# A change to a kernel

A Trainium2 kernel in raw Bass. Each change is traced through the code before it is run; then its result is given, and at the end why.

## The inputs

From the reference program:

~~~python
D_MODEL = 1024
BATCH = 1
SEQ = 512
DEPTH = 1
D_MIX = D_MODEL
ATT_HEADS = 8
ATT_HEAD_DIM = 64
ATT_WIDTH = ATT_HEADS * ATT_HEAD_DIM
DILATED_PATTERNS = ((128, 1), (512, 4), (2048, 16))
Q_BLOCK = 128
ROPE_THETA = 10000.0
GLA_HEADS = 4
GLA_KEY_DIM = 64
GLA_VAL_DIM = 128
GLA_KEY_WIDTH = GLA_HEADS * GLA_KEY_DIM
GLA_VAL_WIDTH = GLA_HEADS * GLA_VAL_DIM
GLA_GATE_RANK = 16
GLA_GATE_NORMALIZER = 16.0
GLA_CHUNK = 64
IN_SPLITS = (ATT_WIDTH, ATT_WIDTH, ATT_WIDTH, GLA_KEY_WIDTH, GLA_KEY_WIDTH,
             GLA_VAL_WIDTH, GLA_VAL_WIDTH, GLA_GATE_RANK)
D_IN = sum(IN_SPLITS)
N_EXPERTS = 32
TOP_K = 4
D_FF = D_MODEL
SWIGLU_LIMIT = 7.0
SWIGLU_ALPHA = 1.702
MOE_BLOCK = 128
NORM_EPS = 1e-6
N_MOD = 6
CHUNK = 64
D_MIX_2 = D_MODEL
D_POOL = D_MIX_2 // 2
POOL_WINDOWS = (2, 4, 8, 16)
N_POOL_GROUPS = len(POOL_WINDOWS)
POOL_GROUP = D_POOL // N_POOL_GROUPS
D_RWKV = D_MIX_2 - D_POOL
RWKV_HEAD = 64
N_RWKV_HEADS = D_RWKV // RWKV_HEAD
DECAY_LORA = 64
def setup_inputs(seed=0):
    out = dict(first_inputs(seed))
    for name, value in second_inputs(seed + 1).items():
        if name != "x":
            out[name + "_2"] = value
    return out
def setup_inputs(seed=0):
    import zlib
    import numpy as np
    out = dict(_drawn_inputs(seed))
    spreads = {}
    factors = {'b_gate_up': 6.79,
     'b_down': 8.0,
     'g_post_ffn': 3.218,
     'pool_scale_2': 3.828,
     'a0_2': 3.377,
     'k_k_2': 7.205,
     'k_a_2': 2.739,
     'gn_gain_2': 3.206,
     'gn_bias_2': 7.855}
    for name, (base, spread) in spreads.items():
        noise = np.random.default_rng([zlib.crc32(name.encode()), seed]).standard_normal(out[name].shape)
        drawn = base * np.exp(spread * noise) if base else spread * noise
        out[name] = __import__('jax').numpy.asarray(drawn.astype(out[name].dtype))
    for name, factor in factors.items():
        out[name] = (out[name] * factor).astype(out[name].dtype)
    return out
~~~

## The kernel

This version passes the check below. Parts that the changes do not touch are left out, as marked.

~~~python
from contextlib import ExitStack
import numpy as np
import concourse.bass as bass
from concourse import mybir
F32 = mybir.dt.float32
F32R = mybir.dt.float32r
I32 = mybir.dt.int32
U32 = mybir.dt.uint32
ALU = mybir.AluOpType
ACT = mybir.ActivationFunctionType
AX = mybir.AxisListType
P = 128
S = 512
NT = S // P
D = 1024
KT = D // P
HA, DA = 8, 64
HG, DK, DV = 4, 64, 128
RANK = 16
D_IN = 3 * HA * DA + 2 * HG * DK + 2 * HG * DV + RANK
QA, KA, VA = 0, 512, 1024
QG, KG, VG, RG, LR = 1536, 1792, 2048, 2560, 3072
NE, TOPK = 32, 4
SLOTS = 32
QUARTERS = 4
EXTRA = (S * TOPK) // (SLOTS + 1)
NBLK = NE + EXTRA
PLACES = -(-S // SLOTS)
CODES = NE * PLACES
LINE = 32
ENDS = 2 * P
# ... lines 32 to 38 stand in the diff
AHEAD = 4
PART = CHUNK // QUARTERS
GLU = PART // 2
GN_EPS = 64e-5
EPS = 1e-6
LIMIT, ALPHA = 7.0, 1.702
GLU_MAX = float(ALPHA * LIMIT / (1.0 + np.exp(-ALPHA * LIMIT)))
CH = 64
D_IN2 = 3200
NF2 = D_IN2 // P
LOG_DECAY = float(np.exp(-0.5))
WINDOWS = (2, 4, 8, 16)
MU0, W00, A00, KK0, KA0, RK0, GG0, GB0, PS0 = 0, 13, 17, 21, 25, 29, 33, 37, 41
NCOL = 45
NCOL1 = 4 * KT
BLOCK, ONES, CUM, SUF, BEFORE, CAUSAL = range(6)
IDENT = 6
# ... lines 56 to 112 left out
    pos = np.arange(16)
# ... lines 114 to 117 left out
        self.sem, self.n = sem, 0
# ... lines 119 to 128 left out
        self.sb = lambda n, s, dt=F32, at=None: (at or ctx).enter_context(nc.sbuf_tensor(n, s, dt))
        self.sem = lambda n: ctx.enter_context(nc.semaphore(n))
# ... lines 131 to 139 left out
        def sem(name):
            own.append(self.nc.alloc_semaphore(name))
            return own[-1]
# ... lines 143 to 145 left out
        return self.pp[n // 2][:, (n % 2) * 512:(n % 2) * 512 + 512]
def flat(ap):
    return ap.rearrange("p a b -> p (a b)")
def persistent(k):
    k.ident = k.sb("ident", [P, P])
    k.eps = k.sb("eps", [P, LINE])
    k.dest = k.sb("dest", [P, NT, TOPK], I32)
    k.gates = k.sb("gates", [P, NT, TOPK])
    k.gate_e = k.sb("gate_e", [P, NT, NE])
def routing(k, scope):
    k.top = k.sb("top", [P, NT, 8], at=scope)
    k.onehot = k.sb("onehot", [P, NT, TOPK, NE], at=scope)
    k.slots = k.sb("slots", [P, CODES], I32, at=scope)
    k.lane = k.sb("unit_lane", [P, P], at=scope)
    k.place = k.sb("place", [P, NT, TOPK], at=scope)
    k.inside = k.sb("inside", [P, NT, TOPK], at=scope)
# ... lines 162 to 168 stand in the diff
    nc, d = k.nc, k.d
    k.sq = k.sb("sq", [P, NSQ - 1, P], at=front)
# ... lines 171 to 177 stand in the diff
    scratch = flat(k.x[:])
    by_tile = lambda n: scratch[:, n * NT * KW:(n + 1) * NT * KW].rearrange("p (t n) -> p t n", t=NT)
    la, k.kl, tmp = by_tile(0), by_tile(1), scratch[:, 2 * NT * KW:3 * NT * KW]
    lrT, w_lr = tmp[0:32, 0:S], tmp[0:32, S:S + KW]
    cross = scratch[:, 3 * NT * KW:4 * NT * KW].rearrange("p (a h n) -> p a h n", a=2, n=DA // 2)
    WB = 512
    HEAD = D // WB
    ROWS = 4 * D // WB
    WM = 256
    NIN = D_IN // WM
    WIDE = D_IN - (NIN - 1) * WM
    SLICES = (0, 1, 2, 3, NIN - 1, 6, 7, 8, 9, 4, 5, 10)
    LR_AT, LAST = SLICES.index(NIN - 1), NIN - 1
# ... lines 191 to 197 stand in the diff
        acc = sb("mod_acc", [P, 2, WB])
        gain = sb("gain", [P, D])
        table = sb("rope_table", [P, NT, 2, 2, DA // 2])
        col = sb("col_1", [P, NCOL1])
        ccol = sb("ccol", [P, 3, KT])
        s_col = sb("scale_col", [P, KT])
        b_col = sb("shift_col", [P, KT])
        b_row = (k.slots[0:1, :].bitcast(F32), k.onehot[0:1].rearrange("p t c e -> p (t c e)"))
        sumsq = sb("sumsq", [P, NT])
        rstd = sb("rstd", [P, NT])
        squares = lambda t: normed(t)
        normed = lambda t: k.proj[:, t, D:2 * D]
        turned = lambda q: k.proj[:, q // 2, D_IN - D + q % 2 * S:D_IN - D + (q % 2 + 1) * S]
        silu_c = ccol[:, 1, :]
        c_in = col[:, 0:KT]
        b_shift = lambda half: col[:, KT + 4 * half:KT + 4 * half + 4]
# ... lines 214 to 272 left out
        first = lambda j: SLICES[j] * WM
# ... lines 274 to 288 left out
        def weights(n):
            kind, j, part = items[n]
            if n in (3, 4):
                return k.proj[:, 2 * n - 6:2 * n - 4, 0:2 * WB].rearrange("p t (k n) -> p t k n", k=2)
# ... lines 293 to 297 left out
        def rows_of(n, q):
            return weights(n)[:, q // 2, q % 2, :] if n in (3, 4) else weights(n)[:, q, :]
# ... lines 300 to 303 left out
        with nc.Block() as block:
            @block.sync
            def _(sp):
                sp.dma_start(col[:], d["cols_1"]).then_inc(col_in, 16)
                sp.dma_start(k.x[:], d["x"].rearrange("(t p) n -> p t n", p=P)).then_inc(x_in, 16)
                for n, (kind, j, part) in enumerate(items):
# ... lines 310 to 323 left out
                    if kind == "in":
                        w = w_in[:, :, first(j):first(j) + width(j)]
# ... lines 326 to 328 left out
                    if n in (3, 4):
                        for t in range(2):
                            sp.dma_start(weights(n)[:, t], w[:, 2 * t:2 * t + 2, :]).then_inc(stage_in[place(n)], 16)
                        continue
                    sp.dma_start(weights(n), w).then_inc(stage_in[place(n)], 16)
            @block.scalar
            def _(act):
# ... lines 336 to 349 left out
                def mod_copy(b):
                    act.wait_ge(mod_ps, b + 1)
                    act.activation(flat(k.mod[:])[:, b * WB:(b + 1) * WB], k.bank(0), ACT.Copy
                                   ).then_inc(mod_done, 1)
                def shift_copy(half):
                    act.wait_ge(shift_done, 2 * half + 2)
                    act.activation(b_row[half], k.bank(shift_bank[half])[0:1, :], ACT.Copy
                                   ).then_inc(shift_copied, 1)
                def modulate(half):
# ... lines 359 to 362 left out
                    for q in range(4 * half, 4 * half + 4):
                        act.wait_ge(h_ready, q + 1)
                        act.activation(hT[:, 0, q, :], turned(q), ACT.Copy).then_inc(hT_high, 1)
                def high(j):
# ... lines 367 to 370 left out
                    act.activation(of_slice(w_hi, j), weights(n), ACT.Copy).then_inc(w_high, 1)
                def turned_copy(n):
                    t, part = n // 2, n % 2
                    act.wait_ge(turn_ps, n + 1)
                    act.activation(k.proj[:, t, part * S:(part + 1) * S], k.bank(turn_bank[n]), ACT.Copy
                                   ).then_inc(qkT_ready, 1)
                def decayed_copy(t):
                    act.wait_ge(qkdT_ps, t + 1)
                    act.activation(k.proj[:, t, QG:QG + 2 * KW], k.bank(decayed_bank[t]), ACT.Copy
                                   ).then_inc(qkdT_ready, 1)
                def beside(j, t):
                    if (j, t) == (5, 3):
                        act.wait_ge(lr_ps, 1)
                        act.wait_ge(w_lr_in, 16)
                        act.activation(lrT[0:RANK, :], k.bank(2)[0:RANK, :], ACT.Copy).then_inc(lr_ready, 1)
# ... lines 386 to 422 left out
                for t in range(NT):
                    for half in range(2):
                        act.wait_ge(x_turned, 2 * t + half + 1)
                        out = k.proj[:, 2 * half:2 * half + 2, D_IN - D:].rearrange("p a (b s) -> p a b s", b=2)
                        act.activation(out[:, :, :, t * P:(t + 1) * P],
                                       k.bank(4 + 2 * (t % 2) + half).rearrange("p (a b n) -> p a b n", a=2, b=2),
                                       ACT.Copy).then_inc(xT_ready, 1)
# ... lines 430 to 435 left out
                for j in range(NIN):
                    if 2 <= j < 2 + ROWS:
                        mod_copy(j - 2)
                    for t in range(NT):
                        act.wait_ge(proj_ps, j * NT + t + 1)
                        kind = ACT.Silu if first(j) + WM > RG else ACT.Copy
                        out = k.proj[:, t, first(j):first(j) + width(j)]
                        if width(j) > WM:
                            act.activation(out[:, WM:], k.bank(4 + t)[:, WM:width(j)], ACT.Copy)
# ... lines 445 to 456 left out
            def _(pe):
# ... lines 458 to 486 left out
                def project(j, qs=range(KT)):
# ... lines 488 to 490 left out
                    for t in range(NT):
# ... lines 492 to 494 left out
                        for q in qs:
                            if j == 0 and t == 0:
                                pe.wait_ge(hT_ready, q + 1)
                            for a, b in ((0, hi), (0, lo), (1, hi)):
                                mm = pe.matmul(k.bank(4 + t)[:, 0:w], hT[:, a, q, tt], b[:, q, :],
# ... lines 500 to 504 left out
                def turn(n):
                    t, part = n // 2, n % 2
                    for q in range(4):
                        at = part * S + q * P
                        mm = pe.transpose(k.bank(turn_bank[n])[:, q * P:(q + 1) * P], k.proj[:, t, at:at + P],
                                          k.ident[:])
                    mm.then_inc(turn_ps, 1)
                def turn_decayed(t):
                    for q in range(4):
                        at = QG + q * P
                        mm = pe.transpose(k.bank(decayed_bank[t])[:, q * P:(q + 1) * P], k.proj[:, t, at:at + P],
                                          k.ident[:])
                    mm.then_inc(qkdT_ps, 1)
                def beside(j, t):
                    if (j, t) == (5, 3):
                        for n in range(NT):
                            mm = pe.transpose(k.bank(2)[0:RANK, n * P:(n + 1) * P], k.proj[:, n, LR:LR + RANK],
# ... lines 522 to 611 left out
            def _(dve):
# ... lines 613 to 621 left out
                def products(n, a, first):
                    kind, j, part = items[n]
                    arrived(dve, n)
                    for q in range(KT // 2):
                        w = rows_of(n, q)
                        c = silu_c[:, KT // 2 * part + q:KT // 2 * part + q + 1]
                        for side in range(2):
                            at = slice(side * WB // 2, (side + 1) * WB // 2)
                            if part == 0 and q == 0 and first is None:
                                ins = dve.tensor_scalar(a[:, at], w[:, at], c, None, ALU.mult)
                            else:
                                before = first if part == 0 and q == 0 else a
# ... lines 634 to 651 left out
                def low(j):
                    n = items.index(("in", j, 0))
                    dve.wait_ge(w_high, j + 1)
                    dve.tensor_tensor(of_slice(w_lo, j), weights(n), of_slice(w_hi, j).bitcast(F32), ALU.subtract
# ... lines 656 to 666 left out
                def turned_low(half):
                    for q in range(4 * half, 4 * half + 4):
                        dve.wait_ge(hT_high, q + 1)
                        dve.tensor_tensor(hT[:, 1, q, :], turned(q), hT[:, 0, q, :].bitcast(F32), ALU.subtract
# ... lines 671 to 686 left out
                def rotate(t):
                    dve.wait_ge(proj_done, 3 * NT + t + 1)
                    x = k.proj[:, t, 0:2 * S].rearrange("p (h two n) -> p h two n", two=2, n=DA // 2)
# ... lines 690 to 700 left out
                for j in range(2, NIN):
# ... lines 702 to 720 left out
                    if j == 10:
# ... lines 722 to 726 left out
                        part = k.proj[:, :, QG:QG + KW]
# ... lines 728 to 730 left out
                    if j == 11:
                        rotate(3)
                        part = k.proj[:, :, KG:KG + KW]
# ... lines 734 to 742 left out
def mixers(k, front):
    nc, d = k.nc, k.d
    KW, VW = HG * DK, HG * DV
    NCH = S // CH
    pairs = [(i, m) for i in reversed(range(NT)) for m in range(HA // 2)]
    NP = len(pairs)
    PER = HA // 2
    halves = [slice(0, DA), slice(DA, P)]
    FORM_AT = (0, 3, 7, 11)
    OUT_AT = tuple(n + 1 for n in FORM_AT)
    by_vector = lambda p: pairs[p][0] < NT // 2
    copied = [0, 0]
    copy_of = []
    for p in range(NP):
        copied[by_vector(p)] += 1
        copy_of.append((by_vector(p), copied[by_vector(p)]))
# ... lines 759 to 765 stand in the diff
        sem = k.stage_semaphores(ctx)
        scores = sb("scores", [P, 2, S])
        probs = sb("probs", [P, 2, S])
        probsT = sb("probsT", [P, 2, 2, S])
        negmax = sb("negmax", [P, 2 * NP])
        rowsum = sb("rowsum", [P, 2 * NP])
        inv = sb("inv", [P, 2 * NP])
        att = sb("gla_att", [P, HG, P])
        state = sb("gla_state", [P, NCH, 2, DV])
        square = sb("gla_square", [P, 2, VW])
        g_gla = sb("g_gla", [P, DV])
        zeros = flat(k.catT[:, KT // 2:KT // 2 + 2, :])
        by_pair = lambda ap: ap.rearrange("p (a n) -> p a n", a=PER)
        by_head = lambda ap: ap.rearrange("p (h n) -> p h n", h=HG)
        gain_in = sem("g_gla_in")
        zeros_set = sem("zeros_set")
# ... lines 782 to 798 left out
        o_summed = sem("o_summed")
        o_gated = sem("o_gated")
        def copy_probs(eng, p):
            n = (pairs[p][0] + 1) * P
            eng.wait_ge(probsT_ps, 2 * p + 2)
            if p >= 2:
                eng.wait_ge(pv_done, p - 1)
            out = probsT[:, p % 2, :, 0:n]
            src = k.pp[1][:, :].rearrange("p (a n) -> p a n", a=2)[:, :, 0:n]
            if by_vector(p):
                eng.tensor_copy(out, src).then_inc(probsT_ready[1], 1)
            else:
                eng.activation(out, src, ACT.Copy).then_inc(probsT_ready[0], 1)
        def wait_copied(eng, p):
            own, n = copy_of[p]
            eng.wait_ge(probsT_ready[own], n)
        with nc.Block() as block:
# ... lines 816 to 822 stand in the diff
                sp.wait_ge(zeros_out, 16)
            @block.tensor
            def _(pe):
                def score(p):
                    i, m = pairs[p]
                    n = (i + 1) * P
                    if p:
                        pe.wait_ge(scores_masked, 2 * p)
                    for two in range(2):
                        pe.matmul(k.bank(two)[:, 0:n], k.proj[halves[two], i, QA + m * P:QA + (m + 1) * P],
                                  k.proj[halves[two], 0:i + 1, KA + m * P:KA + (m + 1) * P],
                                  start=True, stop=True).then_inc(scores_ps, 1)
                def turn_probs(p):
                    i, m = pairs[p]
                    if p:
                        wait_copied(pe, p - 1)
                    for two in range(2):
# ... lines 840 to 844 left out
                def values(p):
# ... lines 846 to 849 left out
                    for j in range(i + 1):
                        for two in range(2):
                            h = 2 * m + two
                            mm = pe.matmul(k.bank(4 + p // PER % 2)[halves[two], m * P:(m + 1) * P],
                                           k.proj[:, j, VA + h * DA:VA + (h + 1) * DA],
# ... lines 855 to 869 left out
                def form(t):
# ... lines 871 to 875 left out
                    for h in range(HG):
                        r = halves[h % 2]
                        at = h // 2 * P
                        pe.matmul(k.bank(6 + h % 2)[:, at:at + P], k.proj[r, t, KG + at:KG + at + P],
                                  k.proj[r, t, QG + at:QG + at + P], start=True, stop=True)
                    for h in range(HG):
                        for c in range(2):
                            at = 2 * P + h // 2 * DV
                            mm = pe.matmul(k.bank(6 + c)[halves[h % 2], at:at + DV],
                                           k.kl[halves[c], t, h * DK:(h + 1) * DK],
                                           k.proj[halves[c], t, VG + h * DV:VG + (h + 1) * DV],
                                           start=True, stop=True)
                    mm.then_inc(form_ps, 1)
                def outputs(t):
# ... lines 890 to 892 left out
                    for h in range(HG):
                        pe.matmul(out(h), att[:, h, :], k.proj[:, t, VG + h * DV:VG + (h + 1) * DV],
                                  start=(h < 2), stop=True, skip_group_check=True)
                    for h in range(HG):
                        r = halves[h % 2]
                        for c in range(2):
                            at = QG + h // 2 * P + c * CH
                            mm = pe.matmul(out(h)[halves[c], :], k.proj[r, t, at:at + CH],
# ... lines 901 to 915 left out
            def _(act):
# ... lines 917 to 931 left out
                def copy_inverse(g):
                    i = pairs[g * PER][0]
                    act.wait_ge(inv_ps, g + 1)
                    act.activation(k.catT[:, 0:PER, i * P:(i + 1) * P], by_pair(k.bank(6)), ACT.Copy
# ... lines 936 to 947 left out
            def _(dve):
# ... lines 949 to 969 left out
                def gate_gain(t):
                    r = by_head(k.proj[:, t, RG:RG + VW])
# ... lines 972 to 993 left out
                def gate(t):
# ... lines 995 to 997 left out
                    dve.tensor_tensor(split(k.cat[:, t, :]), o, split(k.proj[:, t, RG:RG + VW]), ALU.mult
# ... lines 999 to 1029 left out
def stage_router(k, front):
    nc, d = k.nc, k.d
    with ExitStack() as ctx:
        sb = lambda n, s, dt=F32: k.sb(n, s, dt, at=ctx)
        sem = k.stage_semaphores(ctx)
# ... lines 1035 to 1069 left out
        y_ps = sem("y_ps")
# ... lines 1071 to 1077 left out
        h2T_ready = sem("h2T_ready")
        logits_ps = sem("logits_ps")
        chosen_ready = sem("chosen_ready")
        rank_ps = sem("rank_ps")
        total_ps = sem("total_ps")
        onehots_ready = sem("onehots_ready")
        slots_ps = sem("slots_ps")
        plan_ready = sem("plan_ready")
        plan_ps = sem("plan_ps")
        rank_bank = lambda t: k.bank((1, 3)[t % 2])
        total_bank = k.bank(4)
        with nc.Block() as block:
            @block.sync
            def _(sp):
                sp.dma_start(k.x[:], d["x"].rearrange("(t p) n -> p t n", p=P)).then_inc(x_in, 16)
                sp.dma_start(w_router[:], d["router_w"].rearrange("(k p) n -> p k n", p=P)).then_inc(const_in, 16)
                sp.dma_start(b_router[:], row(d["router_b"][0:1, :])).then_inc(const_in, 16)
# ... lines 1095 to 1103 stand in the diff
                    sp.dma_start(d["h2"][t * P:(t + 1) * P, :], h2[:, t, :]).then_inc(h2_out, 16)
                sp.wait_ge(h2_out, 16 * NT)
                sp.wait_ge(gate2_out, 16)
                sp.wait_ge(x_out, 16 * NT)
            @block.tensor
            def _(pe):
                ident = k.ident[:]
                ones_sq = k.sq[:, ONES, :]
                def turn_cat(t):
                    pe.wait_ge(cat_ready, t + 1)
                    if t >= 2:
                        pe.wait_ge(catT_ready, t - 1)
                    for q in range(KT // 2):
                        mm = pe.transpose(k.bank(t % 2)[:, q * P:(q + 1) * P], k.cat[:, t, q * P:(q + 1) * P], ident)
                    mm.then_inc(cat_ps, 1)
                def project(t, half, parts=(0, 1)):
                    if t >= 2 and half == 0:
# ... lines 1121 to 1123 left out
                    for n in parts:
                        for q in range(half * KT // 2, (half + 1) * KT // 2):
                            mm = pe.matmul(k.pp[1 + t % 2][:, n * 512:(n + 1) * 512],
                                           turned[:, q, t * P:(t + 1) * P],
                                           k.w_out[:, q, n * 512:(n + 1) * 512],
                                           start=(q == 0), stop=(q == KT - 1))
                    if half and parts[-1] == 1:
                        mm.then_inc(y_ps, 1)
# ... lines 1132 to 1163 left out
                pe.wait_ge(k.w_out_in, 16)
# ... lines 1165 to 1207 left out
            def _(act):
# ... lines 1209 to 1211 left out
                def evac(bank0, ps, ready, t):
                    for part in range(2):
                        act.wait_ge(ps, 2 * t + part + 1)
                        act.activation(turned[:, 4 * part:4 * part + 4, t * P:(t + 1) * P],
                                       k.bank(bank0 + part).rearrange("p (a b) -> p a b", b=P),
                                       ACT.Copy).then_inc(ready, 1)
                def y_norm(t):
                    act.wait_ge(y_ps, t + 1)
# ... lines 1220 to 1229 left out
                def cat_copy(t):
                    act.wait_ge(cat_ps, t + 1)
                    act.activation(turned[:, KT // 2:, t * P:(t + 1) * P],
                                   k.bank(t % 2).rearrange("p (a b) -> p a b", b=P), ACT.Copy).then_inc(catT_ready, 1)
# ... lines 1234 to 1338 left out
                dve.tensor_scalar(unit_lane[:], insides, col[:, 0:1], None, ALU.is_equal)
                chain(dve.tensor_scalar(col[:, 3:4], col[:, 3:4], float(PLACES - 1), None, ALU.min))
                dve.scalar_tensor_tensor(col[:, 1:2], col[:, 0:1], float(PLACES), col[:, 3:4], ALU.mult, ALU.add
                                         ).then_inc(plan_ready, 1)
                dve.tensor_scalar(k.table[:, ENDS:ENDS + NE], cnt[0:1, 1, :], -1.0, None, ALU.add)
                dve.tensor_copy(k.table[:, TABLE - 1:TABLE], cnt[0:1, 1, NE - 1:NE])
                dve.tensor_scalar(k.table[:, TABLE - 2:TABLE - 1], cnt[0:1, 1, NE - 1:NE], -1.0, None, ALU.add)
                dve.wait_ge(slots_ps, NT)
                dve.tensor_scalar(k.slots[:], k.bank(2)[:, 0:CODES], float(QUARTERS), token[:, NT:NT + 1], ALU.mult,
                                  ALU.add)
                dve.wait_ge(plan_ps, 1)
                dve.tensor_copy(k.lane[:], k.bank(5)[:, 2 * P:3 * P])
                dve.tensor_copy(k.table[:, 0:2 * P], k.bank(5)[0:1, 0:2 * P])
BY_DVE = slice(0, 2 * PART)
BY_ACT = slice(2 * PART, 3 * PART)
def stage_experts(k):
    nc, d = k.nc, k.d
    with ExitStack() as ctx:
        sb = lambda n, s, dt=F32: k.sb(n, s, dt, at=ctx)
        sem = k.stage_semaphores(ctx)
        staging = sb("staging", [P, STAGED * CHUNK])
        ring = sb("ring", [P, RING, CHUNK - PART])
        bias = sb("bias", [P, 2, PART], F32R)
        quarter = sb("quarter", [P, P])
        pick = sb("pick", [P, P], F32R)
        slot = sb("slot", [P, LINE], I32)
        landing = sb("rows_landing", [P, D // QUARTERS])
        rows = sb("rows", [P, D // QUARTERS])
        rowsT = sb("rowsT", [P, 2, P])
        lin = k.bank(1)[:, 0:GLU]
        glu = sb("glu", [P, GLU])
        hT = sb("hiddenT", [P, 2, P])
        y = sb("y_rows", [P, D // QUARTERS])
        leaving = sb("rows_leaving", [P, D // QUARTERS])
        gsum = sb("gsum", [P, LINE])
        raw_bias = ring[:, RING - 1, 0:PART]
        hidden = glu
        raw_in = k.raw_in
        bias_in = sem("bias_in")
        bias_set = sem("bias_set")
# ... lines 1379 to 1388 left out
        rows_free = sem("rows_free")
        rows_moved = sem("rows_moved")
        rows_ps = sem("rows_ps")
        rowsT_ready = sem("rowsT_ready")
        chunk_in = sem("chunk_in")
        dve_filled = sem("dve_filled")
        act_filled = sem("act_filled")
        chunk_done = sem("chunk_done")
        lin_ready = sem("lin_ready")
        glu_ready = sem("glu_ready")
        hidden_ready = sem("hidden_ready")
        turned_ps = sem("hidden_turned_ps")
        hT_ready = sem("hiddenT_ready")
        y_read = sem("expert_y_read")
        y_due = sem("expert_y_due")
        y_free = sem("expert_y_free")
# ... lines 1405 to 1411 stand in the diff
            return eng.value_load(k.table[0:1, TABLE - 1:TABLE], min_val=NE, max_val=NBLK)
        def expert_on(eng, i):
            return eng.value_load(k.table[0:1, bass.ds(i, 1)], min_val=0, max_val=NE - 1)
        def after(eng, sem, n):
# ... lines 1416 to 1427 stand in the diff
        def store_of(n):
            return d["expert_rows"][bass.ds(n, SLOTS), :].rearrange("r (c n) -> c r n", c=QUARTERS)
        with nc.Block() as block:
            @block.sync
            def _(sp):
                up = lambda e, q: d["w_gate_up"][(e * KT + q) * P:(e * KT + q + 1) * P, :]
                down = lambda e, m: d["w_down"][(e * 4 + m) * P:(e * 4 + m + 1) * P, :]
                def free(c, last):
                    if c < KT:
                        sp.wait_ge(chunk_done, last * CHUNKS + (c + 1))
                    else:
                        sp.wait_ge(chunk_done, last * CHUNKS + (CHUNKS + c + 1))
                def arrived(m):
                    sp.wait_ge(raw_in[m % STAGED], 16 * (m // STAGED + 1))
                    sp.sem_inc(chunk_in, 1)
                for c in range(QUARTERS):
# ... lines 1444 to 1446 left out
                for m in range(EARLY - AHEAD):
                    arrived(m)
                for m in range(EARLY, NE * CHUNKS):
                    e, c = m // CHUNKS, m % CHUNKS
                    old = m - STAGED
# ... lines 1452 to 1456 left out
                    sp.dma_start(staging[:, m % STAGED * CHUNK:(m % STAGED + 1) * CHUNK],
                                 up(e, c) if c < KT else down(e, c - KT)).then_inc(raw_in[m % STAGED], 16)
# ... lines 1459 to 1513 left out
            def _(pe):
# ... lines 1515 to 1522 left out
                def add_bias(i):
                    pe.wait_ge(pick_ready, i + 1)
                    first = not (isinstance(i, int) and i == 0)
                    if first:
                        pe.wait_ge(lin_ready, i)
                        pe.wait_ge(glu_ready, i)
                    for part in range(2):
                        mm = pe.matmul(k.bank(0), pick[:], bias[:, part, :], start=first and part == 0,
                                       stop=not first and part == 1, skip_group_check=True)
                    mm.then_inc(pick_used, 1)
                def up(i, e, qs=range(KT)):
                    first = isinstance(i, int) and i == 0
                    for q in qs:
# ... lines 1536 to 1539 left out
                        for c in range(QUARTERS):
                            w = ring[:, q % RING, (c - 1) * PART:c * PART] if c else staged(i, e, q, 0, PART)
                            mm = pe.matmul(k.bank(0)[c * SLOTS:(c + 1) * SLOTS, :], rowsT[:, q % 2, row], w,
                                           start=first and q == 0, stop=not first and q == KT - 1,
                                           skip_group_check=True)
                        mm.then_inc(chunk_done, 1)
# ... lines 1546 to 1551 left out
                def down(n, i, e):
                    for m in range(4):
                        if m == 0:
                            pe.wait_ge(hT_ready, n + 1)
                            after(pe, y_read, n)
                        filled(pe, i, KT + m)
                        for b in range(2):
                            for c in range(QUARTERS):
                                w = (ring[:, (KT + m) % RING, (c - 1) * PART + b * GLU:(c - 1) * PART + (b + 1) * GLU] if c
                                     else staged(i, e, KT + m, b * GLU, GLU))
                                mm = pe.matmul(k.bank(4)[c * SLOTS:(c + 1) * SLOTS, 0:GLU],
                                               hT[:, b, m * SLOTS:(m + 1) * SLOTS], w,
                                               start=(m == 0 and b == 0), stop=(m == 3 and b == 1))
                        mm.then_inc(chunk_done, 1)
                turn_rows(0, y)
                up(0, 0, range(0, KT // 2))
                turn_rows(1)
                up(0, 0, range(KT // 2, KT))
                pe.wait_ge(bias_ready, 1)
# ... lines 1571 to 1577 stand in the diff
                with pe.Fori(1, units) as i:
                    up(i, expert_on(pe, i))
                    down(i - 1, i, expert_on(pe, i - 1))
                    turn_hidden(i)
                    turn_rows(i + 2)
                    add_bias(i + 1)
                end = pe.value_load(k.table[0:1, TABLE - 2:TABLE - 1], min_val=NE - 1, max_val=NBLK - 1)
                pe.wait_ge(chunk_done, units * CHUNKS)
                pe.sem_inc(chunk_done, KT)
                down(end, units, NE - 1)
            @block.scalar
            def _(act):
                units = units_on(act)
                def fill(i, e, pos):
                    act.wait_ge(chunk_in, e * CHUNKS + (pos + 1))
                    after(act, chunk_done, i * CHUNKS + (pos - RING + 1))
                    act.activation(ring[:, pos % RING, BY_ACT], staged(i, e, pos, 3 * PART, PART), ACT.Copy
                                   ).then_inc(act_filled, 1)
# ... lines 1596 to 1598 left out
                    act.activation(glu[:], k.bank(0)[:, 0:GLU], ACT.Silu, scale=ALPHA).then_inc(glu_ready, 1)
                def hidden_turned(i):
                    act.wait_ge(turned_ps, i + 1)
                    act.wait_ge(chunk_done, i * CHUNKS + CHUNKS)
                    act.activation(hT[:].rearrange("p b n -> p (b n)"), k.bank(2)[:, 0:2 * P], ACT.Copy,
                                   scale=1.0 / ALPHA).then_inc(hT_ready, 1)
                def rows_turned(i, done):
                    act.wait_ge(rows_ps, i + 1)
                    after(act, chunk_done, done)
                    act.activation(rowsT[:].rearrange("p b n -> p (b n)"), k.bank(6)[:, 0:2 * P], ACT.Copy
                                   ).then_inc(rowsT_ready, 1)
                def read_y(n, done):
                    act.wait_ge(chunk_done, done)
                    act.wait_ge(y_free, n + 1)
                    act.activation(y[:], k.bank(4)[:, 0:GLU], ACT.Copy).then_inc(y_read, 1)
                rows_turned(0, 0)
                for pos in range(RING - 1):
# ... lines 1616 to 1633 stand in the diff
                hidden_turned(0)
                with act.Fori(1, units) as i:
                    e = expert_on(act, i)
                    for pos in range(AHEAD_FILLED, KT):
                        fill(i, e, pos)
                    e_before = expert_on(act, i - 1)
                    for pos in range(KT, CHUNKS):
                        fill(i, e_before, pos)
                    gate(i)
                    rows_turned(i + 1, i * CHUNKS + KT)
                    e_next = expert_on(act, i + 1)
                    for pos in range(AHEAD_FILLED):
                        fill(i + 1, e_next, pos)
                    read_y(i - 1, i * CHUNKS + CHUNKS)
                    hidden_turned(i)
                act.wait_ge(act_filled, units * CHUNKS + AHEAD_FILLED)
                act.sem_inc(act_filled, KT - AHEAD_FILLED)
                for pos in range(KT, CHUNKS):
                    fill(units, NE - 1, pos)
# ... lines 1653 to 1657 left out
            def _(dve):
                chain = k.dve_chain.on(dve)
                units = units_on(dve)
                def fill(i, e, pos):
                    dve.wait_ge(chunk_in, e * CHUNKS + (pos + 1))
                    after(dve, chunk_done, i * CHUNKS + (pos - RING + 1))
                    dve.tensor_copy(ring[:, pos % RING, BY_DVE], staged(i, e, pos, PART, 2 * PART)
                                    ).then_inc(dve_filled, 1)
                def linear(i):
                    dve.wait_ge(chunk_done, i * CHUNKS + KT)
                    if isinstance(i, int):
# ... lines 1669 to 1673 left out
                def finish_hidden(i):
                    dve.wait_ge(glu_ready, i + 1)
                    dve.wait_ge(lin_ready, i + 1)
                    dve.scalar_tensor_tensor(hidden[:], glu[:], GLU_MAX, lin, ALU.min, ALU.mult
                                             ).then_inc(hidden_ready, 1)
                def pick_expert(i):
                    after(dve, pick_used, i)
                    dve.tensor_scalar(pick[:], quarter[:], k.lane[:, bass.ds(i, 1)], None, ALU.mult
                                      ).then_inc(pick_ready, 1)
                for pos in range(RING - 1):
                    fill(0, 0, pos)
                dve.wait_ge(bias_in, 64)
                dve.tensor_scalar(raw_bias[:, GLU:], raw_bias[:, GLU:], 1.0, None, ALU.add).then_inc(bias_set, 1)
                dve.wait_ge(quarter_in, 16)
                pick_expert(0)
                dve.wait_ge(bias_high, 1)
# ... lines 1690 to 1709 stand in the diff
                    e = expert_on(dve, i)
                    for pos in range(AHEAD_FILLED, KT):
                        fill(i, e, pos)
                        if pos == AHEAD_FILLED + 1:
                            pick_expert(i + 1)
                    e_before = expert_on(dve, i - 1)
                    for pos in range(KT, CHUNKS - 1):
                        fill(i, e_before, pos)
                    linear(i)
                    fill(i, e_before, CHUNKS - 1)
                    finish_hidden(i)
                    e_next = expert_on(dve, i + 1)
                    for pos in range(AHEAD_FILLED):
                        fill(i + 1, e_next, pos)
                dve.wait_ge(dve_filled, units * CHUNKS + AHEAD_FILLED)
                dve.sem_inc(dve_filled, KT - AHEAD_FILLED)
                for pos in range(KT, CHUNKS):
                    fill(units, NE - 1, pos)
# ... lines 1728 to 1732 left out
                scratch = staging[:, spare % STAGED * CHUNK:spare % STAGED * CHUNK + choices * NE]
                starts = scratch.rearrange("p (a e) -> p a e", e=NE)
                first = gsum[:, 0:choices]
                dve.wait_ge(chunk_done, units * CHUNKS)
                chain(dve.tensor_tensor(starts, onehot, k.base[:].unsqueeze(1).broadcast_to([P, choices, NE]),
                                        ALU.mult))
                chain(dve.tensor_reduce(first, starts, AX.X, ALU.add))
                chain(dve.tensor_tensor(first, first, flat(k.place[:]), ALU.add))
                chain(dve.scalar_tensor_tensor(flat(k.dest[:]), first, float(SLOTS), flat(k.inside[:]), ALU.mult,
# ... lines 1742 to 1766 left out
def stage_second(k):
# ... lines 1768 to 1787 left out
    at = lambda f, size: spent[:, f * (S + 1):f * (S + 1) + size]
# ... lines 1789 to 1793 left out
    with ExitStack() as ctx:
        sb = lambda n, s, dt=F32: k.sb(n, s, dt, at=ctx)
        sem = k.stage_semaphores(ctx)
        hT = sb("h3T", [P, 2, KT, S], F32R)
# ... lines 1798 to 1871 left out
        with nc.Block() as block:
# ... lines 1873 to 1906 left out
            def _(pe):
# ... lines 1908 to 1957 left out
                for n in range(NF2):
# ... lines 1959 to 1992 left out
                    for q in range(KT):
                        for a, w, b in ((0, w_hi, 0), (1, w_hi, 1), (2, w_lo, 0)):
                            mm = pe.matmul(k.bank(n % 4), w[:, n % NW, q, :], hT[:, b, q, :],
# ... lines 1996 to 1998 left out
            def _(act):
# ... lines 2000 to 2012 left out
                def h_high(t):
                    for part in range(2):
                        act.wait_ge(h_ps, 2 * t + part + 1)
                        act.activation(hT[:, 0, 4 * part:4 * part + 4, t * P:(t + 1) * P],
                                       k.bank(6 + part).rearrange("p (a b) -> p a b", b=P),
                                       ACT.Copy).then_inc(hT_high, 1)
                def high(n):
# ... lines 2020 to 2022 left out
                    act.activation(w_hi[:, n % NW], stage[:, n % 3], ACT.Copy).then_inc(w_high, 1)
# ... lines 2024 to 2026 left out
                for m in range(2 * NT):
                    act.activation(diag[:, m, :], k.ident[:], ACT.Copy,
                                   scale=k.gates[:, m // 2, m % 2:m % 2 + 1]).then_inc(diag_ready, 1)
                    if m == 1:
                        act.wait_ge(gateT_ps, 1)
                        act.activation(gateT, k.bank(4)[0:3 * NE, :], ACT.Copy).then_inc(gateT_ready, 1)
                        act.wait_ge(b_in, 48)
                        act.activation(b_split, b_down, ACT.Copy).then_inc(b_high, 1)
# ... lines 2035 to 2044 left out
                for n, f in enumerate(tiles):
# ... lines 2046 to 2049 left out
                    act.activation(out, k.bank(n % 4), ACT.Silu if f >= G_B or G_A <= f < G_A + 4
                                   else ACT.Copy).then_inc(z_ready, 1)
# ... lines 2052 to 2085 left out
                    if n in POOL_AT:
                        g = POOL_AT.index(n)
                        act.wait_ge(side_ps, POOL + g + 1)
                        act.activation(k.y_pool[:, g, :], side_bank(POOL + g), ACT.Copy,
                                       scale=k.cols[:, PS0 + g:PS0 + g + 1]).then_inc(pool_scaled, 1)
                    if n == V_TURN_AT:
                        act.wait_ge(kk_normed, 4)
                        for t in range(NT):
                            act.wait_ge(side_ps, VTURN + t + 1)
                            act.activation(k.v_tok[:, t, :], side_bank(VTURN + t), ACT.Copy).then_inc(v_copied, 1)
# ... lines 2096 to 2130 left out
            def _(dve):
# ... lines 2132 to 2155 left out
                def h_low(t):
                    for part in range(2):
                        dve.wait_ge(hT_high, 2 * t + part + 1)
                        own = (slice(4 * part, 4 * part + 4), slice(t * P, (t + 1) * P))
                        dve.tensor_tensor(hT[:, 1, own[0], own[1]],
                                          k.bank(6 + part).rearrange("p (a b) -> p a b", b=P),
                                          hT[:, 0, own[0], own[1]].bitcast(F32), ALU.subtract
# ... lines 2163 to 2272 left out
def stage_rwkv(k):
# ... lines 2274 to 2277 left out
    with ExitStack() as ctx:
        sb = lambda n, s, dt=F32: k.sb(n, s, dt, at=ctx)
        sem = k.stage_semaphores(ctx)
# ... lines 2281 to 2295 left out
        at = lambda f: spent[:, f * (S + 1):f * (S + 1) + 4 * S]
# ... lines 2297 to 2313 left out
        chunk = lambda c: slice(c * CH, (c + 1) * CH)
        kappa_of = lambda rows, j, c: k.kappa[rows, j, chunk(c)]
        rho_of = lambda rows, j, c: k.rho[rows, j, chunk(c)]
        beta_of = lambda rows, j, c: k.beta[rows, j, chunk(c)]
# ... lines 2318 to 2360 left out
        y_ps = sem("rwkv_y_ps")
# ... lines 2362 to 2378 left out
        with nc.Block() as block:
# ... lines 2380 to 2392 left out
            def _(pe):
# ... lines 2394 to 2549 left out
                for c in range(NCH):
# ... lines 2551 to 2557 left out
                    by_state(1, c, rho_of).then_inc(y_ps, 1)
# ... lines 2559 to 2595 left out
            def _(act):
                chain = k.act_chain.on(act)
                for t in range(NT):
                    act.wait_ge(prod_ps, 8 * t + 3)
                    act.activation(by_parity(mT[:, t]), two_banks(2), ACT.Copy).then_inc(act_read, 1)
                    act.wait_ge(prod_ps, 8 * t + 6)
                    act.activation(beta_tok[:, t, :], k.bank(2), ACT.Copy)
                    act.activation(kappa_tok[:, t, :], k.bank(3), ACT.Copy).then_inc(act_read, 1)
                    act.wait_ge(prod_ps, 8 * t + 7)
                    act.activation(known[:, t, 0], two_banks(2, 0), ACT.Copy)
                    act.activation(known[:, t, 1], two_banks(2, 1), ACT.Copy).then_inc(act_read, 1)
                    act.wait_ge(prod_ps, 8 * t + 8)
                    act.activation(y_v[:, t, :], k.bank(6), ACT.Copy).then_inc(act_read, 1)
                def copy_solveT(s, t):
                    act.wait_ge(solveT_ps, NT * s + t + 1)
                    act.activation(solveT[:, t].rearrange("p m a n -> p (m a n)"), k.bank(2 * t), ACT.Copy).then_inc(solveT_ready, 1)
                for t in range(NT):
                    copy_solveT(0, t)
                for s in range(NL):
                    for t in range(NT):
                        act.wait_ge(p_ps, NT * s + t + 1)
                        act.activation(p[:, t], two_banks(t), ACT.Copy).then_inc(p_ready, 1)
# ... lines 2618 to 2622 left out
                for t in range(NT):
                    act.wait_ge(solved_ps, t + 1)
                    act.activation(half_of(solved[:, t], 0), by_pair(k.bank(2 * t)).rearrange("p a k two n -> p a k (two n)"),
                                   ACT.Copy).then_inc(solved_low, 1)
                for t in range(NT):
                    act.wait_ge(out_ps, t + 1)
                    act.activation(out_w[:, t], by_head(k.pp[t][:, :])[:, 1], ACT.Copy).then_inc(out_w_ready, 1)
                for t in range(NT):
                    act.wait_ge(w_ps, t + 1)
                    act.activation(k.alpha[:, 2 * t:2 * t + 2].rearrange("p c j n -> p j c n"),
                                   k.bank(2 * t).rearrange("p (j c n) -> p j c n", j=4, c=2), ACT.Copy).then_inc(w_copied, 1)
                for t in range(NT):
# ... lines 2635 to 2640 left out
                    act.activation(yb[:, :, tokens(t)], by_tile(k.bank((0, 0, 6, 7)[t])), ACT.Copy
# ... lines 2642 to 2648 left out
            def _(dve):
# ... lines 2650 to 2732 left out
                for c in range(NCH):
# ... lines 2734 to 2742 left out
                    dve.wait_ge(y_ps, c + 1)
# ... lines 2744 to 2769 left out
def build(nc, dram):
    with ExitStack() as ctx:
        k = Core(nc, ctx, dram)
        persistent(k)
        with ExitStack() as routed:
            routing(k, routed)
            with ExitStack() as weights:
                early_weights(k, weights)
                with ExitStack() as front:
                    stage_front(k, front)
                    mixers(k, front)
                    stage_router(k, front)
# ... lines 2782 to 2794 left out
def kernel(**inputs):
# ... lines 2796 to 2798 left out
    arrays = {
# ... lines 2800 to 2802 left out
        "w_gate_up": a["w_gate_up"][0].reshape(NE, KT, P, QUARTERS, GLU, 2).transpose(
            0, 1, 2, 3, 5, 4).reshape(NE * KT * P, CHUNK),
        "w_down": a["w_down"][0].reshape(NE, 4, 2, P, QUARTERS, GLU).transpose(0, 1, 3, 4, 2, 5).reshape(
            NE * 4 * P, CHUNK),
# ... lines 2807 to 2817 left out
    for n in ("w_mod", "w_in", "w_out", "router_w", "b_down", "w_in_2", "pool_w_2", "w_up_2", "a_up_2",
# ... lines 2819 to 2837 left out
~~~

## The check

Each version is built for the chip and then run in the instruction-level simulator with its race detector on. The run must end, and the outputs must be finite and agree with the reference within bounds. A version can fail by a data race, a semaphore race, a deadlock, NaN or inf, wrong values, a read of memory that it has not written, or a refusal by the build. The simulator fills memory that was never written with NaN and refuses most reads of bytes that still belong to an earlier tile. The race detector takes semaphore waits and drains, with what follows from them, as order. Queue order serves between TensorE's matmuls and transposes, except in the row-tile case below; on another engine it does not order a compute instruction's write after an earlier compute instruction's read, whatever the distance. It also counts as data races, when nothing orders them, two engines on one PSUM bank and 32-partition quadrant, reads included; two matmuls from different row tiles of one tiling mode into one bank and quadrant; and two Pool instructions in which different Q7 cores both read or both write the same 16 partitions, the cores being counted from each operand's start partition. A wait on an engine's compute instruction covers its earlier compute instructions. Most reads of SBUF or PSUM bytes last written under another tensor's name are refused, padding included.

## Change 1, to the kernel above

~~~diff
--- before.py
+++ after.py
@@ -32,7 +32,8 @@
 TABLE = ENDS + NE + LINE
 CHUNK = 2048
 CHUNKS = 12
-EARLY = 6
+EARLY = 10
+UNDER_PROJ = 6
 STAGED = 23
 RING = 3
 AHEAD_FILLED = RING - 1
@@ -162,7 +163,10 @@
     k.base = k.sb("base", [P, NE], at=scope)
     k.table = k.sb("table", [1, TABLE], I32, at=scope)
 def early_weights(k, weights):
-    k.early = k.sb("early", [P, NT * D_IN], at=weights)
+    start = k.nc.sbuf_base
+    k.early = k.sb("early", [P, NT * D_IN + KT * D], at=weights)
+    k.under_w_out = start + 4 * NT * D_IN
+    k.w_out = k.early[:, NT * D_IN:].rearrange("p (k n) -> p k n", k=KT)
     k.raw_in = [k.sem(f"raw_in{m}") for m in range(STAGED)]
     k.early_slab = lambda m: k.early[:, m * CHUNK:(m + 1) * CHUNK]
 def stage_front(k, front):
@@ -171,7 +175,7 @@
     k.x = k.sb("x", [P, NT, D], at=front)
     k.gate2 = k.sb("gate2", [P, D], at=front)
     k.mod = k.sb("mod", [P, 4, D], at=front)
-    k.proj = k.early[:].rearrange("p (t n) -> p t n", t=NT)
+    k.proj = k.early[:, 0:NT * D_IN].rearrange("p (t n) -> p t n", t=NT)
     k.log_count = k.sb("log_count", [P, NT, S], at=front)
     k.decay = k.sb("decay", [P, 2, NCH], at=front)
     KW = HG * DK
@@ -191,7 +195,7 @@
     with ExitStack() as ctx:
         sb = lambda n, s, dt=F32: k.sb(n, s, dt, at=ctx)
         sem = k.stage_semaphores(ctx)
-        hT = sb("hT", [P, 2, KT, S], F32R)
+        hT = nc.alloc_sbuf_tensor_at("hT", [P, 2, KT, S], F32R, offset=k.under_w_out)
         stage = sb("stage", [P, 3, KT * WIDE])
         w_hi = sb("w_in_hi", [P, 2, KT * WIDE], F32R)
         w_lo = sb("w_in_lo", [P, 2, KT * WIDE], F32R)
@@ -759,7 +763,6 @@
     k.cat = k.sb("cat", [P, NT, VW], at=front)
     k.catT = k.sb("catT", [P, KT, S], at=front)
     k.o_sums = k.sb("o_sums", [P, NT * HG], at=front)
-    k.w_out = k.sb("w_out", [P, KT, D], at=front)
     k.w_out_in = k.sem("w_out_in")
     with ExitStack() as ctx:
         sb = lambda n, s, dt=F32: k.sb(n, s, dt, at=ctx)
@@ -816,7 +819,7 @@
             @block.sync
             def _(sp):
                 sp.dma_start(g_gla[:], row(d["g_gla"][0:1, :])).then_inc(gain_in, 16)
-                sp.dma_start(k.w_out[:], d["w_out"].rearrange("(k p) n -> p k n", p=P)).then_inc(k.w_out_in, 16)
+                sp.dma_start(k.w_out, d["w_out"].rearrange("(k p) n -> p k n", p=P)).then_inc(k.w_out_in, 16)
                 sp.wait_ge(zeros_set, 1)
                 sp.dma_start(d["expert_rows"].rearrange("(b p) n -> p b n", p=SLOTS)[:, NE:, :],
                              zeros[0:SLOTS, :].unsqueeze(1).broadcast_to([SLOTS, EXTRA, D])).then_inc(zeros_out, 16)
@@ -1095,9 +1098,17 @@
                 sp.dma_start(count[:], d["count"]).then_inc(const_in, 16)
                 sp.dma_start(token[:], d["token"]).then_inc(const_in, 16)
                 sp.dma_start(d["gate2"], k.gate2[0:1, :]).then_inc(gate2_out, 16)
-                for m in range(EARLY):
-                    sp.dma_start(k.early_slab(m), d["w_gate_up"][m * P:(m + 1) * P, :]).then_inc(k.raw_in[m], 16)
-                for t in range(NT):
+                def early_chunk(m):
+                    chunk = (d["w_gate_up"][m * P:(m + 1) * P, :] if m < KT
+                             else d["w_down"][(m - KT) * P:(m - KT + 1) * P, :])
+                    sp.dma_start(k.early_slab(m), chunk).then_inc(k.raw_in[m], 16)
+                for m in range(UNDER_PROJ):
+                    early_chunk(m)
+                for t in range(NT):
+                    if t == NT - 1:
+                        sp.wait_ge(y_ps, NT)
+                        for m in range(UNDER_PROJ, EARLY):
+                            early_chunk(m)
                     sp.wait_ge(x_ready, t + 1)
                     sp.dma_start(d["x_mixed"][t * P:(t + 1) * P, :], k.x[:, t, :]).then_inc(x_out, 16)
                     sp.wait_ge(h2_ready, t + 1)
@@ -1405,7 +1416,6 @@
         y_seen = sem("expert_y_seen")
         y_out = sem("expert_y_out")
         last_out = sem("expert_last_out")
-        settled = sem("early_settled")
         gate_diff = sem("gate_diff")
         gate_exp = sem("gate_exp")
         def units_on(eng):
@@ -1416,12 +1426,8 @@
             if not isinstance(n, int) or n > 0:
                 eng.wait_ge(sem, n)
         def staged(i, e, c, first, size):
-            if isinstance(i, int) and i == 0 and c < EARLY:
-                return k.early_slab(c)[:, first:first + size]
             at = (e * CHUNKS + c) % STAGED * CHUNK + first
             return staging[:, bass.ds(at, size)]
-        def own_slot(m):
-            return staging[:, m * CHUNK:(m + 1) * CHUNK]
         def filled(eng, i, pos):
             eng.wait_ge(act_filled, i * CHUNKS + (pos + 1))
             eng.wait_ge(dve_filled, i * CHUNKS + (pos + 1))
@@ -1571,7 +1577,6 @@
                 add_bias(0)
                 pe.wait_ge(chunk_done, KT)
                 pe.sem_inc(chunk_done, CHUNKS - KT)
-                pe.wait_ge(settled, EARLY)
                 turn_hidden(0)
                 turn_rows(2)
                 add_bias(1)
@@ -1616,18 +1621,12 @@
                     fill(0, 0, pos)
                 act.wait_ge(bias_set, 1)
                 act.activation(bias[:, 0, :], raw_bias, ACT.Copy).then_inc(bias_high, 1)
-                for pos in range(RING - 1, 6):
+                for pos in range(RING - 1, KT):
                     fill(0, 0, pos)
-                for m in (1, 3, 5):
-                    act.wait_ge(chunk_done, m + 1)
-                    act.activation(own_slot(m), k.early_slab(m), ACT.Copy).then_inc(settled, 1)
-                fill(0, 0, 6)
-                fill(0, 0, 7)
                 act.wait_ge(act_filled, KT)
                 act.sem_inc(act_filled, CHUNKS - KT)
                 gate(0)
                 rows_turned(1, KT)
-                act.wait_ge(settled, EARLY)
                 e_next = expert_on(act, 1)
                 for pos in range(AHEAD_FILLED):
                     fill(1, e_next, pos)
@@ -1690,20 +1689,14 @@
                 dve.tensor_tensor(bias[:, 1, :], raw_bias, bias[:, 0, :].bitcast(F32), ALU.subtract
                                   ).then_inc(bias_ready, 1)
                 dve.wait_ge(bias_ready, 1)
-                for pos in range(RING - 1, 6):
+                for pos in range(RING - 1, KT):
                     fill(0, 0, pos)
-                for m in (0, 2, 4):
-                    dve.wait_ge(chunk_done, m + 1)
-                    dve.tensor_copy(own_slot(m), k.early_slab(m)).then_inc(settled, 1)
-                fill(0, 0, 6)
-                fill(0, 0, 7)
                 pick_expert(1)
                 dve.wait_ge(dve_filled, KT)
                 dve.sem_inc(dve_filled, CHUNKS - KT)
                 linear(0)
                 finish_hidden(0)
                 e_next = expert_on(dve, 1)
-                dve.wait_ge(settled, EARLY)
                 for pos in range(AHEAD_FILLED):
                     fill(1, e_next, pos)
                 with dve.Fori(1, units) as i:
~~~

### Trace

1. The hunks, in order.
 - Constants: `EARLY` goes from 6 to 10, and `UNDER_PROJ = 6` is new.
 - `early_weights`: `k.early` grows by `KT * D`. `k.under_w_out` and the view `k.w_out` are new.
 - `stage_front`: `k.proj` becomes a slice of `k.early`. `hT` is placed at the fixed offset `k.under_w_out`.
 - `mixers`: the separate `w_out` tensor goes, and its DMA now targets the view.
 - `stage_router`, sync queue: `early_chunk` sends six chunks at once, and four more after `sp.wait_ge(y_ps, NT)`.
 - `stage_experts`: semaphore `settled` goes, as do `own_slot` and the early branch of `staged`.
 - PE, ACT and DVE: the `settled` waits go, and so do the six copies from `early_slab` into `own_slot`. Fills of positions 2 to 7 become one loop.

2. Sizes of `early`. `NT * D_IN` = 4 x 3088 = 12352 words, or 49408 B. `KT * D` = 8192 words, or 32768 B. The total is 20544 words, 82176 B. Ten slabs of 2048 words need 20480, so slab 9 ends inside the tensor. Slab 6 is words 12288 to 14335: its first 64 words are the end of `proj`, and the rest lies in `w_out`.

3. Is space lost? In the front stage, `hT` took 2 x 8 x 512 x 4 = 32768 B and now sits on the `w_out` bytes. In the mixers, `w_out` took the same 32768 B inside `front`. The sums stay level in both stages.

4. Can `hT` and `w_out` collide? `hT` is written and read in the front Block, under the name `hT`. `k.w_out` is filled by a DMA issued in the mixers' Block, which follows the front Block, and it is then read under the name `early`, which is the name the DMA wrote. PE waits for `k.w_out_in` at 16 before projecting. The offset equals the start of `early` plus 49408, a multiple of 4, so the F32R operand is aligned. No fault is visible here.

5. Late chunks over `w_out`. `project` reads `k.w_out[:, q, ...]` and increments with `if half and parts[-1] == 1: mm.then_inc(y_ps, 1)`, once per tile. `sp.wait_ge(y_ps, NT)` needs 4, which the last tile's last matmul gives. The Trainium skill's PSUM page states that MATMULs start and complete in program order, so every earlier read of `w_out` is over by then. Slabs 6 to 9 are written only afterwards, which settles this race.

6. Could that wait deadlock? At t = 3, sp has already stored tiles 0 to 2 and waits on PE's `y_ps`. The `x_mixed` store for tile 3 is held behind it. `y_norm(t)` itself starts from `act.wait_ge(y_ps, t + 1)`, so `x_ready` 4 plausibly comes later still; no printed line makes `y_ps` depend on the store of tile 3.

7. Chunk sources. For m = 0 to 7 the rows are `w_gate_up[m*P...]`, matching `up(0, c)`. For m = 8 and 9 they are `w_down[0:P]` and `w_down[P:2P]`, matching `down(0, 0)` and `down(0, 1)`. Each increments `raw_in[m]` by 16, so `arrived(m)` waits for 16 x (m // 23 + 1) = 16. `range(EARLY - AHEAD)` covers m = 0 to 5, and the main loop starts at m = 10. The remaining `arrived` calls stand in left-out lines 1459 to 1513. The data is right.

8. Where does `staging` lie? It takes 23 x 2048 x 4 = 188416 B. With the old `early` of 49408 B the pair would need 237824 B, over the 229376 B of a 224 KiB partition (Trainium skill, SBUF). The passing version therefore cannot have held both, so `staging` must reuse bytes that `early` gave up. `early_weights(k, weights)` is scoped to `weights`, allocated directly after `routing`; `staging` is the first tensor of `stage_experts`. The natural placement is a common start, where slab m and slot m are the same bytes. The lines that close the scope (2782 to 2794) are left out, but the sum fixes that the two overlap.

9. What were the removed copies then for? With a common start, `act.activation(own_slot(m), k.early_slab(m), ACT.Copy)` and `dve.tensor_copy(own_slot(m), k.early_slab(m))` copy bytes onto themselves. Their value does not change; what changes is the tensor that last wrote them. Until `chunk_done` reached m + 1, the old `staged` returned `k.early_slab(c)` for unit 0, so unit 0 read under `early`. After the copy, later readers used `staging`.

10. Who now writes slots 0 to 9 under the name `staging` before the first read? Writers of `staging`: the sync loop `for m in range(EARLY, NE * CHUNKS)` writes slot m % 23, so m = 10 to 22 fill slots 10 to 22, and m = 23 fills slot 0 for the first time. That trip has old = 0 and sits behind `free`, hence behind consumption of chunk 0. The printed line `scratch = staging[...]` comes at the end. The six copies are gone. Nothing fills slots 0 to 9 earlier.

11. The first reads. ACT starts unit 0 with `fill(0, 0, pos)` for pos 0 and 1. With e = 0, `staged(0, 0, 0, 3 * PART, PART)` gives at = 0 + 1536, so it reads `staging[:, 1536:2048]`. DVE's `fill(0, 0, 0)` reads `staging[:, 512:1536]`, and PE's `up(0, 0)` reads `staged(0, 0, q, 0, PART)`. All have waited for `chunk_in` or the fills, so the DMA data has landed, but it was written by `sp.dma_start(k.early_slab(m), chunk)`, under `early`. The check refuses most reads of bytes last written under another tensor's name. The suspicion does not close: fill of position 0 is met on every schedule.

12. Does any other placement rescue it? If `staging` started elsewhere, slot 0 would be unwritten or hold another tensor's bytes, and the read would be refused all the same. Only a write under `staging` would do, and none exists.

13. Removed waits. `pe.wait_ge(settled, EARLY)` and its ACT and DVE twins ordered readers after the copies; without copies nothing needs them. The fills of 6 and 7 keep `after(eng, chunk_done, ...)`: for pos = 7 the wait is 0 + 7 - 3 + 1 = 5, which PE reaches. The semaphore chain still advances.

14. Ranking. The `w_out` overlay, the late DMAs and the counts hold. The certain fault is unit 0's read of `staging` slots 0 to 9 on bytes that only `early` wrote, met at the first fill, before any expert output. The forecast is that the simulator refuses this read as one of another tile's data.

Verdict before the run: it reads memory that it has not written, or goes out of bounds (chance of passing: 9 in 100).

### Result

The version read memory that it had not written, or went out of bounds.

~~~text
RuntimeError: Attempt to read data for sbuf tensor staging (id: 77) accessed memory that's potentially conflicting with
  - early (line 130, 
~~~

## Trying a fix

Step 11 found it. The message's `staging` (id 77) is the tensor that unit 0's fills read through `staged`; its `early` is the tensor under which `early_chunk` wrote those bytes. "line 130" stands in the entry for `early`, and the message is cut there.

~~~diff
--- before.py
+++ after.py
@@ -169,5 +169,6 @@
     k.w_out = k.early[:, NT * D_IN:].rearrange("p (k n) -> p k n", k=KT)
     k.raw_in = [k.sem(f"raw_in{m}") for m in range(STAGED)]
-    k.early_slab = lambda m: k.early[:, m * CHUNK:(m + 1) * CHUNK]
+    k.staging = k.nc.alloc_sbuf_tensor_at("staging", [P, STAGED * CHUNK], F32, offset=start)
+    k.early_slab = lambda m: k.staging[:, m * CHUNK:(m + 1) * CHUNK]
 def stage_front(k, front):
     nc, d = k.nc, k.d
@@ -1368,5 +1369,6 @@
         sb = lambda n, s, dt=F32: k.sb(n, s, dt, at=ctx)
         sem = k.stage_semaphores(ctx)
-        staging = sb("staging", [P, STAGED * CHUNK])
+        sb("staging_room", [P, STAGED * CHUNK])
+        staging = k.staging
         ring = sb("ring", [P, RING, CHUNK - PART])
         bias = sb("bias", [P, 2, PART], F32R)
~~~

The ten early DMAs now write under `staging`, the name that unit 0 and the loop read, so no copies are needed. `staging_room` keeps the same 188416 B reserved. The risks are that a fixed placement of this length moves the allocation base, which `hT` would not have shown, or that the expert stage starts elsewhere than `start`. A fault behind the first read is also possible. A pass is likelier than not. Chance of passing: 77 in 100.

The patched version passed the check.

The run confirms that the early DMAs and unit 0 may share the name `staging`, and that the fixed placement builds; it was not run on a chip. The early DMAs still write from `start`, which `k.under_w_out` takes as the start of `early`. If `staging_room` starts there too, which rests on left-out lines, unit 0 also reads the same addresses as in the refused version, so the patch likely only quiets the check. It gives up no part of the change.

## Why change 1 failed

The rule is the check's own: most reads of bytes last written under another tensor's name are refused. Before the change, the branch `return k.early_slab(c)[:, first:first + size]` kept unit 0 on the name of the DMA, and the copies into `own_slot(m)` rewrote the bytes for later readers. The copy of chunk m waited for `chunk_done` at m + 1, so the copies alone would not have covered unit 0's reads of that chunk.

Whether a chip would meet the fault turns on addresses. It has no tensor names; with a common start it would read the right data: likely checker only, not run.

The trace in hindsight. The trace reached the real cause; steps 10 and 11 decided it.

Step 9 words one point wrongly: the old `staged` chose `k.early_slab(c)` by `i == 0 and c < EARLY`, not by `chunk_done`. Step 8's common start was inferred with lines 2782 to 2794 left out; the message confirms an overlap with `early`, not the exact start. Step 6 guessed the order of `x_ready`, and step 7 left some `arrived` calls unseen. The patched version leaves those lines alone, so its pass shows that the `y_ps` wait does not deadlock and that the arrival counts hold, and it clears the `w_out` overlay, for the simulator only; the order of `x_ready` stays a guess.

To carry over. When a change deletes a copy between two tensors that share bytes, or moves a read or a write from one's name to the other's, check under which tensor's name each later reader's bytes were last written, even where a copy looks like a move onto itself.
